# A change to a kernel

A Trainium2 kernel in Tile for eight cores. Each change is traced through the code before it is run; then its result is given, and at the end why.

## The inputs

From the reference program:

~~~python
D_MODEL = 1024
BATCH = 1
SEQ = 512
DEPTH = 2
CHUNK = 64
Q_BLOCK = 128
EPS = 1e-6
NEG = -1e30
H_A = 8
DA_NOPE = 64
DA_ROPE = 32
DA_V = 64
Q_LORA = 256
KV_LORA = 128
ROPE_THETA = 10000.0
H_B = 8
DH_B = 64
B_LEFT_CHUNKS = 8
REL_CLIP_B = 256
H_C = 4
DH_C = 64
H_D = 8
KV_D = 2
DH_D = 64
SWA_WINDOW = 128
D_LEFT_CHUNKS = SWA_WINDOW // CHUNK - 1
N_BUCKETS = 32
T5_MAX_DIST = 1024
N_BRANCH = 4
BRANCH_W = 512
N_EXPERTS = 64
TOP_K = 6
D_EXPERT = 256
D_SHARED = 256
ROUTED_SCALE = 2.5
MOE_BLOCK = 128
kernel_name = "hybrid_chunk_causal_mla_diff_swa_moe"
_drawn_inputs = setup_float32
def setup_float32(seed: int = 0) -> dict:
    key = jax.random.key(0)
    ks = jax.random.split(key, 32)
    L, D = DEPTH, D_MODEL
    f32 = jnp.float32
    def nrm(k, shape, scale):
        return jax.random.normal(k, shape, f32) * scale
    def gain(k, shape):
        return 1.0 + 0.02 * jax.random.normal(k, shape, f32)
    in_cols = sum(_in_sizes())
    return {
        "x": nrm(ks[0], (BATCH, SEQ, D), 1.0),
        "c": nrm(ks[1], (BATCH, D), 1.0),
        "ada_w": nrm(ks[2], (L, D, 6 * D), 0.5 * D ** -0.5),
        "ada_b": nrm(ks[3], (L, 6 * D), 0.02),
        "norm_mix_g": gain(ks[4], (L, D)),
        "norm_ffn_g": gain(ks[5], (L, D)),
        "w_in": nrm(ks[6], (L, D, in_cols), D ** -0.5),
        "q_norm_g": gain(ks[7], (L, Q_LORA)),
        "w_q_up": nrm(ks[8], (L, Q_LORA, H_A * (DA_NOPE + DA_ROPE)), Q_LORA ** -0.5),
        "kv_norm_g": gain(ks[9], (L, KV_LORA)),
        "w_kv_up": nrm(ks[10], (L, KV_LORA, H_A * (DA_NOPE + DA_V)), KV_LORA ** -0.5),
        "rel_bias_b": nrm(ks[11], (L, H_B, CHUNK + REL_CLIP_B), 0.2),
        "diff_lambda": nrm(ks[12], (L, 4, DH_C), 0.1),
        "diff_subln_g": gain(ks[13], (L, 2 * DH_C)),
        "sinks_d": nrm(ks[14], (L, H_D), 0.5),
        "t5_table": nrm(ks[15], (N_BUCKETS, H_C + H_D), 0.2),
        "w_branch": nrm(ks[16], (L, N_BRANCH, BRANCH_W, D), BRANCH_W ** -0.5),
        "w_out": nrm(ks[17], (L, D, D), D ** -0.5),
        "router_w": nrm(ks[18], (L, D, N_EXPERTS), D ** -0.5),
        "router_bias": nrm(ks[19], (L, N_EXPERTS), 0.01),
        "w_shared_gu": nrm(ks[20], (L, D, 2 * D_SHARED), D ** -0.5),
        "w_shared_down": nrm(ks[21], (L, D_SHARED, D), D_SHARED ** -0.5),
        "w_exp_gu": nrm(ks[22], (L, N_EXPERTS, D, 2 * D_EXPERT), D ** -0.5),
        "w_exp_down": nrm(ks[23], (L, N_EXPERTS, D_EXPERT, D), D_EXPERT ** -0.5),
        "final_norm_g": gain(ks[24], (D,)),
    }
def setup_float32(seed=0):
    import zlib
    import numpy as np
    out = dict(_drawn_inputs(seed))
    spreads = {}
    factors = {'q_norm_g': 7.285, 'kv_norm_g': 3.164, 'sinks_d': 8.0, 'final_norm_g': 2.87}
    for name, (base, spread) in spreads.items():
        noise = np.random.default_rng([zlib.crc32(name.encode()), seed]).standard_normal(out[name].shape)
        drawn = base * np.exp(spread * noise) if base else spread * noise
        out[name] = __import__('jax').numpy.asarray(drawn.astype(out[name].dtype))
    for name, factor in factors.items():
        out[name] = (out[name] * factor).astype(out[name].dtype)
    return out
def setup_inputs():
    return {k: jnp.asarray(v).astype(jnp.bfloat16) for k, v in setup_float32(0).items()}
~~~

## The kernel

This version passes the check below. Parts that the changes do not touch are left out, as marked.

~~~python
import math
import numpy as np
import ml_dtypes
import concourse.bass as bass
from concourse import mybir
BF = mybir.dt.bfloat16
HF = mybir.dt.float16
F32 = mybir.dt.float32
I32 = mybir.dt.int32
ACT = mybir.ActivationFunctionType
ALU = mybir.AluOpType
AX = mybir.AxisListType
GROUPS = [list(range(8))]
P = 128
KT = 8
# ... lines 16 to 76 left out
def kernel(tc, ins, outs):
# ... lines 78 to 80 left out
    pid = nc.partition_id()
# ... lines 82 to 85 left out
    with ExitStack() as es:
# ... lines 87 to 89 left out
        wp = es.enter_context(tc.sbuf_pool(name="wp", bufs=1))
        wexp = es.enter_context(tc.sbuf_pool(name="wexp", bufs=4))
        act = es.enter_context(tc.sbuf_pool(name="act", bufs=1))
        big = es.enter_context(tc.sbuf_pool(name="big", bufs=7))
        sm = es.enter_context(tc.sbuf_pool(name="sm", bufs=4))
# ... lines 95 to 98 left out
        def mm(p, l, r, start, stop, **k):
            nc.tensor.matmul(p, l, r, start=start, stop=stop, **k)
        def psa(name="mm"):
            return psA.tile([P, 512], F32, name=name, tag="mm")
        def pst(dtype=HF, name="tp"):
            return psT.tile([P, 1024 if dtype == HF else 512], dtype, name=name, tag="t")
        def big8(name, dtype=HF):
            return big.tile([P, 4096], dtype, name=name, tag="big8")
        def pso(name="o"):
            return psO.tile([P, 512], F32, name=name, tag="o")
        def ctile(key, shape, dtype, src=None, eng=None):
# ... lines 110 to 139 left out
        def load_ada(l):
            ts = []
            src = ins["ada_w"][l].rearrange("(k p) n -> p k n", p=P)
# ... lines 143 to 158 left out
        identh = ldc(nc.gpsimd, "identh", [P, P], HF)
# ... lines 160 to 174 left out
        def win_b(t, l):
            win_seg(t, l, 672, pair * 128 + 1952, 128)
            win_seg(t, l, 800, pair * 128 + 2464, 128)
            win_seg(t, l, 928, pid * 64 + 1440, 64)
            win_seg(t, l, 992, quad * 64 + 4128, 64)
            win_seg(t, l, 1056, pair * 128 + 2976, 128)
        def win_c(t, l):
            for n in (2, 3, 0, 1):
                win_seg(t, l, 1184 + 128 * n, pid * P + (4256 + 1024 * n), 128)
        def win_tile():
            return wp.tile([P, KT, 1696], BF, name="win", tag="win")
        win = win_tile()
        win_a(win, 0)
        onesh = cst.tile([P, P], HF, name="onesh")
        nc.vector.memset(onesh[:], 1.0)
        onesD = cst.tile([P, P], F32, name="onesD")
        nc.vector.memset(onesD[:], 1.0 / 1024)
        def rsqrt(dst, ms, p, n):
            it = sm.tile([P, 64], I32, name="rs_i", tag="rs_i", bufs=2)
            ta = sm.tile([P, 64], F32, name="rs_t", tag="rs_t", bufs=2)
            iv, tv = it[0:p, 0:n], ta[0:p, 0:n]
            nc.vector.tensor_scalar(iv, ms.bitcast(I32), 1, None, ALU.arith_shift_right)
            nc.vector.tensor_scalar(dst.bitcast(I32), iv, -1, 0x5F3759DF, ALU.mult, ALU.add)
            for _ in range(2):
                nc.vector.tensor_tensor(tv, dst, dst, ALU.mult)
                nc.vector.scalar_tensor_tensor(tv, tv, -0.5, ms, ALU.mult, ALU.mult)
                nc.vector.scalar_tensor_tensor(dst, tv, 1.5, dst, ALU.add, ALU.mult)
        xT = act.tile([P, KT, 64], F32, name="xT", tag="xT")
        pt = pst(BF, name="ptx")
        for k in range(KT):
            nc.tensor.transpose(pt[:, k * 64:k * 64 + 64], xtok[:, k * P:k * P + P], ident[0:64, 0:64])
        nc.vector.tensor_copy(xT[:].rearrange("p k t -> p (k t)"), pt[:])
        sh3 = [P, KT, 64]
        for i in range(2):
            pp = psa("f5")
            mm(pp[0:12, 0:384], t5t[:], onehot[:, 384 * i:384 * i + 384], True, True)
            nc.scalar.copy(fsb[:, 384 * i:384 * i + 384], pp[0:12, 0:384])
        F5 = dr.tile([12, 768], BF, name="F5")
        nc.sync.dma_start(out=F5[:], in_=fsb)
        fbs = []
        for l in range(2):
            nc.vector.tensor_copy(rows[l][:, 384:640], rows[l][:, 383:384].to_broadcast([1, 256]))
            fb = dr.tile([1, 640], BF, name=f"fb{l}")
            nc.sync.dma_start(out=fb[:], in_=rows[l])
            fbs.append(fb)
# ... lines 220 to 223 left out
        nc.scalar.activation(th[:], cf[:], ACT.Tanh, scale=0.5)
        nc.vector.scalar_tensor_tensor(th[:], th[:], 1.0, cf[:], ALU.add, ALU.mult)
        nc.vector.tensor_scalar(th[:], th[:], 0.5, None, ALU.mult)
        chl = cst.tile([P, KT, 2], BF, name="chl")
# ... lines 228 to 231 left out
        def do_ada(l, ada_t):
            pm = pso("pmod")
# ... lines 234 to 240 left out
        def ada_exchange(l, mod):
            allm = cst.tile([P, KT, 6], F32, name=f"allm{l}")
            with tc.collective(replica_groups=GROUPS, shared_outs=[allm[:]], sems=1) as cc:
                inc = cc.remote_dma_broadcast_einops(allm[:], mod[:], remote_sem=cc.sems[0], repeat="R p f -> S p R f")
                cc.wait_inc(cc.sems[0], inc, acquire=[allm[:]])
            part = allm[:].rearrange("p r s -> p (r s)").rearrange("p (j k) -> p j k", j=6)
            res = []
            for j, g in ((0, vget(gmix[l])), (3, vget(gffn[l]))):
                G = cst.tile([P, KT], F32, name=f"G{l}_{j}")
                nc.vector.scalar_tensor_tensor(G[:], part[:, j + 1, :], 1.0, g[:], ALU.add, ALU.mult)
                res.append((G, part[:, j, :]))
            g1h = cst.tile([P, KT], F32, name=f"g1h{l}")
            nc.vector.tensor_scalar(g1h[:], part[:, 2, :], 0.5, None, ALU.mult)
            return res, g1h, part[:, 5, :]
        mods = [None, None]
# ... lines 256 to 281 stand in the diff
                inc = cc.remote_dma_broadcast_einops(hall, ho[:, 0], remote_sem=cc.sems[0], repeat="R p k t -> S p k R t")
                cc.wait_inc(cc.sems[0], inc, acquire=[hall])
            nc.vector.tensor_tensor(ho[:, 1], hf[:], ho[:, 0], ALU.subtract)
            return hbuf.rearrange("p (k t) -> p k t", k=KT), ho
        def softmax(pS, W):
            negm = sm.tile([P, 1], F32, name="negm", tag="negm", bufs=8)
            nc.vector.tensor_reduce(negm[:], pS[:, 0:W], axis=AX.X, op=ALU.max, negate=True)
            pr = sm.tile([P, 512], HF, name="prob", tag="prob", bufs=3) if W <= 512 else None
            s = sm.tile([P, 1], F32, name="sum", tag="sum", bufs=8)
            nc.scalar.activation(pr[:, 0:min(W, 512)], pS[:, 0:W], ACT.Exp, bias=negm[:], accum_out=s[:])
            ri = sm.tile([P, 1], F32, name="ri", tag="ri", bufs=8)
            nc.vector.reciprocal(ri[:], s[:])
            return pr, ri
        def transposeP(pr, nb):
            pp = pst(name="ptp")
            for j in range(nb):
                nc.tensor.transpose(pp[:, j * P:j * P + P], pr[:, j * P:j * P + P], identh[:])
            PT = sm.tile([P, 512], HF, name="PT", tag="PT", bufs=3)
            nc.vector.tensor_copy(PT[:, 0:nb * P], pp[:, 0:nb * P])
            return PT
        def load_small1(l, W):
            wqu = wp.tile([P, 2, P], BF, name="wqu", tag="wqu")
            qs = ins["w_q_up"][l].rearrange("(k p) n -> p k n", p=P)
            if l:
                gate(wqu[0:1, 0, 0:1])
            nc.sync.dma_start(out=wqu[:, :, 0:96], in_=qs[:, :, bass.ds(pid * 96, 96)])
            nc.sync.dma_start(out=wqu[:, :, 96:112], in_=qs[:, :, bass.ds(pid * 96 + 80, 16)])
            nc.sync.dma_start(out=wqu[:, :, 112:128], in_=qs[:, :, bass.ds(pid * 96 + 64, 16)])
            wkvu = wp.tile([P, P], BF, name="wkvu", tag="wkvu")
            nc.sync.dma_start(out=wkvu[:], in_=ins["w_kv_up"][l][:, bass.ds(pid * P, P)])
            gqb = wp.tile([P, 3], BF, name="gqb", tag="gqb")
            nc.sync.dma_start(out=gqb[:, 0:2], in_=ins["q_norm_g"][l].rearrange("(k p) -> p k", p=P), allow_slow_non_contiguous=True)
            nc.sync.dma_start(out=gqb[:, 2:3], in_=ins["kv_norm_g"][l].rearrange("(k p) -> p k", p=P), allow_slow_non_contiguous=True)
            W.update(wqu=wqu, wkvu=wkvu, gqb=gqb)
        W0 = {}
        load_small1(0, W0)
        def toep(dst, src_row, start, n):
            base = src_row[:, bass.ds(start, n)] if not isinstance(start, int) else src_row[:, start:start + n]
            ap = bass.AP(tensor=base.tensor, offset=base.offset, ap=[[1, P], [1, n]], runtime_checks=base.runtime_checks)
            nc.sync.dma_start(out=dst, in_=ap)
        diag = ldc(nc.sync, "diag", [P, P], BF)
        maskd = ldc(nc.sync, "maskd", [P, 256], BF)
        nc.sync.dma_start(out=maskc, in_=C["maskc"][:][bass.ds(half, 1)].rearrange("a p n -> (a p) n"))
        toep(w2[:, 768:1024], F5[bass.ds(pid + 4, 1), :], 128, 256)
        toep(w2[:, 0:256], F5[bass.ds(pair, 1), :], half * 128, 256)
        toep(w2[:, 256:768], F5[bass.ds(pair, 1), :], (1 - half) * 128, 512)
        for l in range(2):
            toep(w2b[l], fbs[l][0:1, :], 0, 512)
        biasD = [cst.tile([P, 257], BF, name=f"biasD{l}") for l in range(2)]
        for l in range(2):
            nc.sync.dma_start(out=biasD[l][:, 256:257], in_=ins["sinks_d"][l:l + 1, bass.ds(pid, 1)].partition_broadcast(P).rearrange("p a b -> p (a b)"), allow_slow_non_contiguous=True)
            nc.sync.dma_start(out=lts[l], in_=ins["diff_lambda"][l:l + 1].rearrange("a s d -> a (s d)").partition_broadcast(P).rearrange("p a b -> p (a b)"), allow_slow_non_contiguous=True)
        sgl = [vload(nc.sync, ins["diff_subln_g"][l].rearrange("(p a) -> p a", a=1), 1, f"sg{l}") for l in range(2)]
        ropeq = ldc(nc.sync, "ropeq", [P, 512], F32)
        win_c(win, 0)
        def bias_setup():
            biasC = cst.tile([P, 768], BF, name="biasC")
# ... lines 339 to 343 left out
            for l in range(2):
                lam_init = 0.8 - 0.6 * math.exp(-0.3 * l)
                b = cst.tile([P, 512], BF, name=f"biasB{l}")
                nc.vector.tensor_copy(b[:], w2b[l][:, ::-1])
                nc.vector.tensor_tensor(b[:, 384:512], b[:, 384:512], diag[:], ALU.add)
                biasB.append(b)
# ... lines 350 to 353 left out
                nc.vector.tensor_reduce(ls[:], l2[:], axis=AX.X, op=ALU.add)
                nc.scalar.activation(ls[:], ls[:], ACT.Exp)
                lm = cst.tile([P, 1], F32, name=f"lm{l}")
                nc.vector.tensor_tensor(lm[:], ls[:, 1:2], ls[:, 0:1], ALU.subtract)
                nc.vector.tensor_scalar(lm[:], lm[:], -lam_init, None, ALU.add)
                lamt.append(lm)
                sg = vget(sgl[l])
# ... lines 361 to 375 stand in the diff
            wC = wp.tile([P, 4, P], BF, name="wC", tag="wC")
            wb = ins["w_branch"][l]
            for dst, n in ((wD[0:64], 3), (wD[64:128], 3), (wAB[0:64], 0), (wAB[64:128], 1)):
                nc.sync.dma_start(out=dst, in_=wb[n].rearrange("(h p) d -> p h d", p=64)[:, :, bass.ds(pid * P, P)])
            nc.sync.dma_start(out=wC[:], in_=wb[2].rearrange("(h p) d -> p h d", p=P)[:, :, bass.ds(pid * P, P)])
            W.update(wAB=wAB, wD=wD, wC=wC)
        def load_moe(l, W):
            wr = wp.tile([P, 8, 64], BF, name="wr", tag="wr")
            nc.sync.dma_start(out=wr[:], in_=ins["router_w"][l].rearrange("(k p) n -> p k n", p=P))
            rbias = wp.tile([64, 64], BF, name="rbias", tag="rbias")
            nc.sync.dma_start(out=rbias[:], in_=ins["router_bias"][l:l + 1].partition_broadcast(64).rearrange("p a b -> p (a b)"))
            wsg = wp.tile([P, 8, 64], BF, name="wsg", tag="wsg")
# ... lines 388 to 395 stand in the diff
            gate(wo[0][0:1, 0, 0:1])
            for i in range(2):
                nc.sync.dma_start(out=wo[i][:], in_=ins["w_out"][l][512 * i:512 * i + 512, :].rearrange("(k p) n -> p k n", p=P))
            return wo
        for l in range(2):
            lam_init = 0.8 - 0.6 * math.exp(-0.3 * l)
            (G1, sh1), (G2, sh2) = mods[l][0]
            g1h, g2 = mods[l][1], mods[l][2]
            W = W0 if l == 0 else Wn
            h, ho = norm(G1, sh1)
            wqu, wkvu, gqb = W["wqu"], W["wkvu"], W["gqb"]
            pa = psa("pa")
            for i in range(2):
                for k in range(KT):
                    mm(pa[0:64, 0:416], ho[:, i, k, :], win[:, k, 0:416], i + k == 0, i == 1 and k == KT - 1)
            junk = act.tile([64, 256], F32, name="junk", tag="m0")
            ss2 = sm.tile([64, 2], F32, name="ss2", tag="ss2")
# ... lines 413 to 416 left out
            r2 = sm.tile([64, 2], F32, name="r2", tag="r2")
            rsqrt(r2[:], ss2[:], 64, 2)
            gq = wp.tile([P, 3], F32, name="gq", tag="gq")
            nc.vector.tensor_copy(gq[:], gqb[:])
            lo = act.tile([64, 512], F32, name="lo", tag="dx")
# ... lines 422 to 424 left out
            kr = sm.tile([64, 2, 32], F32, name="kr", tag="kr", bufs=2)
# ... lines 426 to 430 left out
            def proj(c0, name):
                pp = psa(name)
# ... lines 433 to 436 left out
            def job_bdq():
                pp = proj(416, "pBDq")
                T["BDq"] = act.tile([P, 512], HF, name="BDq", tag="BDq")
                nc.scalar.mul(T["BDq"][:], pp[:], 0.125)
                yield
            def job_bdk():
                pp = proj(544, "pBDk")
                T["BDk"] = act.tile([P, 512], HF, name="BDk", tag="BDk")
                nc.scalar.copy(T["BDk"][:], pp[:])
                yield
            def job_cq():
# ... lines 448 to 450 left out
                nc.scalar.mul(cqf[:], pp[:], 0.125)
                nc.vector.tensor_copy(Cq[:, 0:128], cqf[:, bass.ds(half * 128, 128)])
                nc.vector.tensor_copy(Cq[:, 128:256], cqf[:, bass.ds(384 - half * 128, 128)])
                T["Cq"] = Cq
                yield
            def job_ck():
                pp = proj(800, "pCk")
                T["Ck"] = act.tile([P, 512], HF, name="Ck", tag="Ck")
                nc.scalar.copy(T["Ck"][:], pp[:])
                yield
            def job_v():
                T["v"] = act.tile([P, 4, 256], HF, name="v", tag="v")
                for a in range(4):
                    pv = psa("pv")
                    for k in range(KT):
                        mm(pv[:, 0:256], h[:, k, a * P:a * P + P], win[:, k, 928:1184], k == 0, k == KT - 1)
                    nc.scalar.copy(T["v"][:, a, :], pv[:, 0:256])
                    yield
            def job_lora():
                ptl = psa("ptl")
# ... lines 471 to 491 left out
            def y_exchange(dst, src):
                with tc.collective(replica_groups=GROUPS, shared_outs=[dst], sems=1) as cc:
                    inc = cc.remote_dma_broadcast_einops(dst, src[:], remote_sem=cc.sems[0], repeat="R p f -> S p R f")
                    cc.wait_inc(cc.sems[0], inc, acquire=[dst])
            A = {}
            gt = []
            def job_aprep():
# ... lines 499 to 509 left out
                kA = act.tile([P, 2, 512], HF, name="kA", tag="kA")
# ... lines 511 to 528 left out
            def job_b(i):
                W = 128 * (i + 1)
# ... lines 531 to 536 left out
                PT = transposeP(pr, i + 1)
# ... lines 538 to 546 left out
            def job_d(i):
                pS = psa("sD")
                w0 = 0 if i else 128
                W = 257 - w0
# ... lines 551 to 557 left out
                PT = transposeP(pr, nb)
# ... lines 559 to 569 left out
            def job_c(sl):
                W = 256 if sl == 0 else 512
# ... lines 572 to 584 left out
                PT = transposeP(p0, nb)
# ... lines 586 to 599 left out
                nc.tensor.transpose(pT[:, 0:128], oc[:], identh[:])
                nc.scalar.activation(ys2[:, 256 + sl * P:384 + sl * P], pT[:, 0:128], ACT.Copy, scale=subg[l][:])
            def job_a(i):
                qA, kA, vA = A["q"], A["k"], A["v"]
                W = 128 * (i + 1)
                pS = psa("sA")
                for ii, (a0, b0) in enumerate(((0, 0), (0, 1), (1, 0))):
                    mm(pS[:, 0:W], qA[:, a0, i * P:i * P + P], kA[:, b0, 0:W], ii == 0, False)
                mm(pS[:, W - P:W], ident[:], diag[:], False, True)
                pr, ri = softmax(pS, W)
                nc.vector.tensor_scalar(pr[:, 0:W], pr[:, 0:W], ri[:], None, ALU.mult)
                yield
                PT = transposeP(pr, i + 1)
                yield
                if "poA" not in A:
                    A["poA"], A["nA"] = pso("oA"), 0
                A["nA"] += 1
                po = A["poA"]
                for j in range(i + 1):
                    mm(po[0:64, i * P:i * P + P], vA[:, j * 64:j * 64 + 64], PT[:, j * P:j * P + P], j == 0, j == i)
                if A["nA"] == 4:
                    nc.scalar.copy(ys1[0:64, :], po[0:64, :])
# ... lines 622 to 633 left out
            if l == 0:
                load_branch(0, W)
                ada[1] = load_ada(1)
                iota = ldc(nc.sync, "iota", [P, P], HF)
# ... lines 638 to 640 left out
                gfin = vecs(nc.sync, ins["final_norm_g"][:], "gfin")
            load_moe(l, W)
            wAB, wD, wC = W["wAB"], W["wD"], W["wC"]
            wr, rbias, wsg, wsd = W["wr"], W["rbias"], W["wsg"], W["wsd"]
            experts = []
            if l == 1:
                experts += [load_expert(l, 0), load_expert(l, 1)]
# ... lines 648 to 651 left out
            if l == 0:
                mod1 = do_ada(1, ada[1])
            gC, gD, gA, gB = gt
            pD1, pD2 = psa("brD1"), psa("brD2")
# ... lines 656 to 658 left out
            pC = pso("brC")
# ... lines 660 to 668 left out
            pA, pB = psa("brA"), psa("brB")
            for rr in range(8):
                mm(pA[:], wAB[0:64, rr, :], y1[0:64, rr, :], rr == 0, rr == 7)
                mm(pB[:], wAB[64:128, rr, :], y1[64:128, rr, :], rr == 0, rr == 7)
            nc.vector.scalar_tensor_tensor(m[0][:], gA[:], 1.0, pA[:], ALU.add, ALU.mult)
            nc.vector.tensor_tensor(m[0][:], m[0][:], m[2][:], ALU.add)
            nc.vector.scalar_tensor_tensor(m[1][:], gB[:], 1.0, pB[:], ALU.add, ALU.mult)
            mg = act.tile([P, 512], HF, name="mg", tag="BDq")
            nc.vector.tensor_tensor(mg[:], m[0][:], m[1][:], ALU.add)
            mo = act.tile([P, KT, 64], HF, name="mo", tag="BDk")
# ... lines 679 to 684 stand in the diff
                    mm(px[d // 4][:, (d % 4) * 64:(d % 4) * 64 + 64], wo[k // 4][:, k % 4, d * P:d * P + P], mo[:, k, :], k == 0, k == KT - 1)
            def x_add(p, g):
                for i in range(2):
                    xv = xT[:, 4 * i:4 * i + 4, :]
                    dx = act.tile([P, 4, 64], F32, name="dx", tag="dx")
                    nc.vector.tensor_tensor(dx[:], p[i][:, 0:256].rearrange("p (k t) -> p k t", t=64), g[:, 4 * i:4 * i + 4].unsqueeze(2).to_broadcast([P, 4, 64]), ALU.mult)
                    nc.vector.tensor_tensor(xv, xv, dx[:], ALU.add)
            x_add(px, g1h)
            if l == 0:
                experts.append(load_expert(l, 0, hold=True))
            h2, ho = norm(G2, sh2)
            pl = pso("plog")
            for i in range(2):
                for k in range(KT):
                    mm(pl[0:64, 0:64], ho[:, i, k, :], wr[:, k, :], i + k == 0, i == 1 and k == KT - 1)
            sc = act.tile([64, 64], F32, name="scores", tag="scores")
            nc.scalar.activation(sc[:], pl[0:64, 0:64], ACT.Tanh, scale=0.5)
# ... lines 702 to 704 left out
            t8 = sm.tile([64, 8], F32, name="t8", tag="t8")
            nc.vector.max(out=t8[:], in_=sel[:])
            gates = act.tile([64, 64], F32, name="gates", tag="gates")
            gs = sm.tile([64, 1], F32, name="gs", tag="gs")
# ... lines 709 to 713 left out
            with tc.collective(replica_groups=GROUPS, shared_outs=[gown[:]], sems=1) as cc:
                inc = cc.remote_dma_broadcast_einops(gown[:], gsend[:], remote_sem=cc.sems[0], rearrange="R p (S e) -> S p R e", sizes={"e": 8})
                cc.wait_inc(cc.sems[0], inc, acquire=[gown[:]])
            while len(experts) < 4:
                experts.append(load_expert(l, len(experts), hold=True))
            if l == 0:
                win = win_tile()
                Wn = {}
# ... lines 722 to 741 stand in the diff
            g128 = sm.tile([P, 32], F32, name="g128", tag="g128", bufs=1)
            nc.vector.tensor_copy(g128[:], pgt[:, 0:32])
            mask = sm.tile([P, 32], HF, name="mask", tag="mask", bufs=1)
            nc.vector.tensor_scalar(mask[:], g128[:], 0.0, None, ALU.is_gt)
            mbig = sm.tile([P, 32], F32, name="mbig", tag="mbig", bufs=1)
            nc.vector.tensor_scalar(mbig[:], mask[:], -8192.0, 8192.0, ALU.mult, ALU.add)
            pc = pso("pcum")
            mm(pc[:, 0:32], trih[:], mask[:], True, False, skip_group_check=True)
            for a in range(1, 4):
                mm(pc[:, 8 * a:32], onesh[:], mask[:, 0:32 - 8 * a], False, a == 3, skip_group_check=True)
            pcn = pso("pcnt")
            for a in range(4):
                mm(pcn[:, 0:8], onesh[:], mask[:, 8 * a:8 * a + 8], a == 0, a == 3)
            pos = sm.tile([P, 32], F32, name="pos", tag="pos", bufs=1)
            nc.vector.tensor_tensor(pos[:], pc[:, 0:32], mbig[:], ALU.add)
            cnt = sm.tile([1, 11], I32, name="cnt", tag="cnt", bufs=1)
            Am = big8("Am")[:].rearrange("p (a e s) -> p a e s", a=4, e=8)
            for e in range(8):
                for a in range(4):
                    nc.vector.tensor_scalar(Am[:, a, e, :], iota[:], pos[:, 8 * a + e:8 * a + e + 1], None, ALU.is_equal)
            cb = sm.tile([P, 8], F32, name="cb", tag="cb", bufs=1)
            nm = sm.tile([P, 4], F32, name="nm", tag="nm", bufs=1)
            eq = sm.tile([P, 3, 8], F32, name="eq", tag="eq", bufs=1)
            nc.vector.tensor_copy(cb[:], pcn[:, 0:8])
            nc.vector.tensor_reduce(nm[:, 0:1], cb[:], axis=AX.X, op=ALU.max)
            nc.vector.tensor_scalar(eq[:, 0], cb[:], nm[:, 0:1], None, ALU.is_equal)
# ... lines 768 to 774 stand in the diff
            nc.vector.tensor_copy(cnt[:, 8:10], nm[0:1, 0:2])
            nc.vector.tensor_copy(cnt[:, 10:11], nm[0:1, 3:4])
            pgo = sm.tile([P, 2, 4], F32, name="pgo", tag="pgo", bufs=1)
            pgm = sm.tile([P, 2, 4, 8], F32, name="pgm", tag="pgm", bufs=1)
            nc.vector.tensor_tensor(pgm[:, 0], pos[:].rearrange("p (a e) -> p a e", a=4), eq[:, 0:1].to_broadcast([P, 4, 8]), ALU.mult)
            nc.vector.tensor_tensor(pgm[:, 1], g128[:].rearrange("p (a e) -> p a e", a=4), eq[:, 0:1].to_broadcast([P, 4, 8]), ALU.mult)
            nc.vector.tensor_reduce(pgo[:], pgm[:], axis=AX.X, op=ALU.add)
            off = sm.tile([P, 1], F32, name="off", tag="off", bufs=1)
            nc.vector.tensor_scalar(off[:], nm[:, 0:1], 128.0, None, ALU.is_le)
            nc.vector.scalar_tensor_tensor(off[:], nm[:, 3:4], 0.5, off[:], ALU.is_gt, ALU.add)
            nc.vector.tensor_scalar(off[:], off[:], 8192.0, -128.0, ALU.mult, ALU.add)
            nc.vector.tensor_scalar(pgo[:, 0], pgo[:, 0], off[:], None, ALU.add)
            am9 = act.tile([P, 4, P], HF, name="am9", tag="m0")
            for a in range(4):
                nc.vector.tensor_scalar(am9[:, a, :], iota[:], pgo[:, 0, a:a + 1], None, ALU.is_equal)
            Xg = [None, None]
            for b in range(2):
                Xg[b] = big8(f"Xg{b}")[:].rearrange("p (k e s) -> p k e s", k=KT, e=4)
                for k in range(KT):
                    pp = psa("pgat")
                    for a in range(4):
                        mm(pp[:], htok[:, a, k * P:k * P + P], Am[:, a, 4 * b:4 * b + 4, :], a == 0, a == 3)
                    if b == 0 or k % 2 == 0:
# ... lines 798 to 807 stand in the diff
                    for k in range(4):
                        for a in range(4):
                            mm(pp[:, k * P:k * P + P], htok[:, a, (4 * k2 + k) * P:(4 * k2 + k) * P + P], am[:, a, :], a == 0, a == 3)
# ... lines 811 to 825 stand in the diff
                    for k in range(KT):
                        mm(pp[:, m4 * P:m4 * P + P], wgu[:, k, m4 * P:m4 * P + P], xs(k), k == 0, k == KT - 1)
                tt = sm.tile([P, 256], F32, name="tt", tag="tt", bufs=2)
                nc.scalar.activation(tt[:], pp[:, 0:256], ACT.Tanh, scale=0.5)
                nc.vector.scalar_tensor_tensor(tt[:], tt[:], 1.0, pp[:, 0:256], ALU.add, ALU.mult)
# ... lines 831 to 846 stand in the diff
                    wgu, wdn = experts[e]
                    ae = gateup(wgu, lambda k, e=e: Xg[e // 4][:, k, e % 4, :])
                    if e < 4:
                        experts.append(load_expert(l, e + 4))
                    if e == 4:
                        eidx = nc.sync.value_load(cnt[0:1, 9:10], min_val=0, max_val=7)
                        experts.append(load_expert(l, eidx))
# ... lines 854 to 908 stand in the diff
                with tc.collective(replica_groups=GROUPS, shared_outs=[yr[:, i]], sems=1) as cc:
                    inc = cc.remote_dma_broadcast_einops(yr[:, i], ysb[:, i].rearrange("p s k t -> p s (k t)"), remote_sem=cc.sems[0], rearrange="R p S f -> S p R f")
# ... lines 911 to 916 stand in the diff
        gf = vget(gfin)
        hf = norm_r(gf)
        fo = act.tile([64, 1024], BF, name="fo", tag="v")
        for i in range(2):
            pf = psa("pf")
            for k in range(4):
                nc.tensor.transpose(pf[0:64, k * P:k * P + P], hf[:, 4 * i + k, :], identf[:])
            (nc.scalar.copy if i else nc.vector.tensor_copy)(fo[:, 512 * i:512 * i + 512], pf[0:64, :])
        fall = wp.tile([64, 8, 1024], BF, name="fall", tag="win")
# ... lines 926 to 929 left out
~~~

## The check

Each version is built for the chip and then run in the instruction-level simulator with its race detector on. The run must end, and the outputs must be finite and agree with the reference within bounds. A version can fail by a data race, a semaphore race, a deadlock, NaN or inf, wrong values, a read of memory that it has not written, or a refusal by the build. The simulator fills memory that was never written with NaN and refuses most reads of bytes that still belong to an earlier tile. Tile gives a tile its slot at its first write; tiles of one tag take their slots in the order in which the code first writes them, while other ready work may be reordered; a deadlock over slots is found when the kernel is built.

## Change 1, to the kernel above

~~~diff
--- before.py
+++ after.py
@@ -256,26 +256,32 @@
         mods[0] = ada_exchange(0, do_ada(0, ada[0]))
         def gate(ap):
             nc.gpsimd.memset(ap, 0.0)
+        def warm(n):
+            pw = pso("warm")
+            for _ in range(n):
+                mm(pw[:], identh[:], onesh[:, 0:1].to_broadcast([P, 512]), True, True)
         def norm_r(G):
             sq = act.tile([P, KT, 64], F32, name="sq", tag="sq")
             nc.scalar.activation(sq[:], xT[:], ACT.Square)
             hf = act.tile([P, KT, 64], F32, name="hf", tag="hf")
             nc.vector.tensor_tensor(hf[:], xT[:], G[:].unsqueeze(2).to_broadcast(sh3), ALU.mult)
+            warm(6)
             s1 = sm.tile([P, 64], F32, name="s1", tag="s1", bufs=1)
             nc.vector.tensor_reduce(s1[:], sq[:].rearrange("p k t -> p t k"), axis=AX.X, op=ALU.add)
             pr = pso("pr")
             mm(pr[:, 0:64], onesD[:], s1[:], True, True)
             ms = sm.tile([P, 64], F32, name="ms", tag="ms", bufs=1)
             nc.vector.tensor_scalar(ms[:], pr[:, 0:64], EPS, None, ALU.add)
+            warm(14)
             r = sm.tile([P, 64], F32, name="r", tag="r", bufs=1)
             rsqrt(r[:], ms[:], P, 64)
             nc.vector.tensor_tensor(hf[:], hf[:], r[:].unsqueeze(1).to_broadcast(sh3), ALU.mult)
             return hf
         def norm(G, sh):
             hf = norm_r(G)
+            ho = act.tile([P, 2, KT, 64], HF, name="ho", tag="ho")
+            nc.vector.tensor_tensor(ho[:, 0], hf[:], sh.unsqueeze(2).to_broadcast(sh3), ALU.add)
             nc.vector.tensor_tensor(hf[:], hf[:], sh.unsqueeze(2).to_broadcast(sh3), ALU.add)
-            ho = act.tile([P, 2, KT, 64], HF, name="ho", tag="ho")
-            nc.scalar.copy(ho[:, 0], hf[:])
             hbuf = big8("hall")[:]
             hall = hbuf.rearrange("p (k r t) -> p k r t", r=8, k=KT)
             with tc.collective(replica_groups=GROUPS, shared_outs=[hall], sems=1) as cc:
@@ -361,15 +367,15 @@
                 nc.vector.tensor_scalar(sg[:], sg[:], 1.0 - lam_init, None, ALU.mult)
                 subg.append(sg)
             return biasB, biasC, lamt, subg
-        def load_expert(l, e, tiles=None, hold=False):
-            t, d = tiles or (wexp.tile([P, KT, 512], BF, name="wgu", tag="wgu", bufs=4), wexp.tile([P, 2, 1024], BF, name="wdn", tag="wdn", bufs=4))
+        def load_expert(l, e, hold=False):
+            t, d = (wexp.tile([P, KT, 512], BF, name="wgu", tag="wgu", bufs=4), wexp.tile([P, 2, 1024], BF, name="wdn", tag="wdn", bufs=4))
             if hold:
                 gate(t[0:1, 0, 0:1])
             src = ins["w_exp_gu"][l, e] if isinstance(e, int) else ins["w_exp_gu"][l][bass.ds(e, 1)].rearrange("a d n -> (a d) n")
             nc.sync.dma_start(out=t[:], in_=src.rearrange("(k p) n -> p k n", p=P))
             src = ins["w_exp_down"][l, e] if isinstance(e, int) else ins["w_exp_down"][l][bass.ds(e, 1)].rearrange("a d n -> (a d) n")
             nc.sync.dma_start(out=d[:], in_=src.rearrange("(k p) n -> p k n", p=P))
-            return t, d
+            return t, [d[:, 0, :], d[:, 1, :]]
         def load_branch(l, W):
             wAB = wp.tile([P, 8, P], BF, name="wAB", tag="wAB")
             wD = wp.tile([P, 8, P], BF, name="wD", tag="wD")
@@ -388,8 +394,8 @@
             sg_src = ins["w_shared_gu"][l].rearrange("(k p) n -> p k n", p=P)
             nc.sync.dma_start(out=wsg[:, :, 0:32], in_=sg_src[:, :, bass.ds(pid * 32, 32)])
             nc.sync.dma_start(out=wsg[:, :, 32:64], in_=sg_src[:, :, bass.ds(pid * 32 + 256, 32)])
-            wsd = wp.tile([32, 1024], BF, name="wsd", tag="wsd")
-            nc.sync.dma_start(out=wsd[:], in_=ins["w_shared_down"][l][bass.ds(pid * 32, 32), :])
+            wsd = wp.tile([P, 1024], BF, name="wsd", tag="wsd")
+            nc.sync.dma_start(out=wsd[96:128, :], in_=ins["w_shared_down"][l][bass.ds(pid * 32, 32), :])
             W.update(wr=wr, rbias=rbias, wsg=wsg, wsd=wsd)
         def load_wo(l):
             wo = [wexp.tile([P, 4, 1024], BF, name="wo", tag="wgu", bufs=4) for _ in range(2)]
@@ -679,6 +685,7 @@
             with tc.collective(replica_groups=GROUPS, shared_outs=[mo[:]], sems=1) as cc:
                 inc = cc.remote_dma_broadcast_einops(mo[:], mg[:], remote_sem=cc.sems[0], rearrange="R p (S f) -> S p R f", sizes={"f": 64})
                 cc.wait_inc(cc.sems[0], inc, acquire=[mo[:]])
+            warm(10)
             px = [psa("pxo"), psa("pxo")]
             for d in range(KT):
                 for k in range(KT):
@@ -722,20 +729,12 @@
                 win_a(win, 1)
                 win_b(win, 1)
                 win_c(win, 1)
-                mods[1] = ada_exchange(1, mod1)
             htok = big8("htok")[:].rearrange("p (a d) -> p a d", a=4)
             for a in range(4):
                 pt = pst(name="pth")
                 for k in range(KT):
                     nc.tensor.transpose(pt[:, k * P:k * P + P], h2[:, k, a * P:a * P + P], identh[:])
                 nc.scalar.copy(htok[:, a, :], pt[:])
-            psg = psa("psg")
-            for k in range(KT):
-                mm(psg[0:64, :], wsg[:, k, :], h2[:, k, :], k == 0, k == KT - 1)
-            st_ = act.tile([32, 512], F32, name="st_", tag="sq")
-            su = act.tile([32, 512], F32, name="su", tag="dx")
-            nc.scalar.activation(st_[:], psg[0:32, :], ACT.Tanh, scale=0.5)
-            nc.scalar.mul(su[:], psg[32:64, :], 0.5)
             pgt = pso("pgt")
             mm(pgt[:, 0:32], identw[:, 64:192], gown[:, 0::2, :], True, False)
             mm(pgt[:, 0:32], identw[:, 0:128], gown[:, 1::2, :], False, True)
@@ -768,7 +767,7 @@
             nc.vector.tensor_tensor(eq[:, 1], eq[:, 0], iota[:, 0:8], ALU.mult)
             nc.vector.tensor_scalar(eq[:, 2], cb[:], 128.0, None, ALU.is_gt)
             nc.vector.tensor_reduce(nm[:, 1:3], eq[:, 1:3], axis=AX.X, op=ALU.add)
-            nc.vector.tensor_scalar(nm[:, 3:4], nm[:, 0:1], 256.0, None, ALU.is_gt)
+            nc.vector.tensor_scalar(nm[:, 3:4], nm[:, 0:1], 224.0, None, ALU.is_gt)
             nc.vector.scalar_tensor_tensor(nm[:, 3:4], nm[:, 2:3], 1.5, nm[:, 3:4], ALU.is_gt, ALU.add)
             nc.vector.tensor_scalar(nm[:, 1:2], nm[:, 1:2], 7.0, None, ALU.min)
             nc.vector.tensor_copy(cnt[:, 0:8], cb[0:1, :])
@@ -798,10 +797,19 @@
                         nc.scalar.copy(Xg[b][:, k, :, :], pp[:].rearrange("p (e s) -> p e s", e=4))
                     else:
                         nc.vector.tensor_copy(Xg[b][:, k, :, :], pp[:].rearrange("p (e s) -> p e s", e=4))
-                if b == 0:
-                    nc.vector.scalar_tensor_tensor(st_[:], st_[:], 1.0, psg[0:32, :], ALU.add, ALU.mult)
-                    aS = act.tile([32, 512], HF, name="aS", tag="gate3")
-                    nc.vector.tensor_tensor(aS[:], st_[:], su[:], ALU.mult)
+            y9 = W["wsd"]
+            ag9 = act.tile([P, 512], HF, name="ag9", tag="m3")
+            psg = psa("psg")
+            for k in range(KT):
+                mm(psg[0:64, :], wsg[:, k, :], h2[:, k, :], k == 0, k == KT - 1)
+            st_ = act.tile([P, 512], F32, name="st_", tag="sq")
+            su = act.tile([P, 512], F32, name="su", tag="dx")
+            nc.scalar.activation(st_[96:128, :], psg[0:32, :], ACT.Tanh, scale=0.5)
+            nc.scalar.copy(su[96:128, :], psg[0:32, :])
+            nc.vector.scalar_tensor_tensor(st_[96:128, :], st_[96:128, :], 1.0, su[96:128, :], ALU.add, ALU.mult)
+            su2 = act.tile([P, 512], F32, name="su2", tag="hf")
+            nc.scalar.mul(su2[96:128, :], psg[32:64, :], 0.5)
+            nc.vector.tensor_tensor(ag9[96:128, :], st_[96:128, :], su2[96:128, :], ALU.mult)
             def gather1(am, xr):
                 for k2 in range(2):
                     pp = psa("pgr")
@@ -811,15 +819,17 @@
                     (nc.scalar.copy if k2 else nc.vector.tensor_copy)(xr[:, 4 * k2:4 * k2 + 4, :], pp[:].rearrange("p (k s) -> p k s", k=4))
             x9 = act.tile([P, KT, P], HF, name="x9", tag="qA")
             gather1(am9, x9)
+            ysb = big8("ysb")[:].rearrange("p (i s k t) -> p i s k t", i=2, s=8, k=4)
+            nc.gpsimd.memset(ysb, 0.0)
             AgT = big8("AgT")[:].rearrange("p (e t) -> p e t", e=8)
-            def scatter_mat(dst, src):
+            def scatter_mat(dst, src, n=P):
                 pt = pst(name="ptA")
                 for a in range(4):
                     ap, gc = src(a)
                     ag = sm.tile([P, P], HF, name="ag", tag="ag", bufs=4)
                     nc.vector.tensor_scalar(ag[:], ap, gc, None, ALU.mult)
                     nc.tensor.transpose(pt[:, a * P:a * P + P], ag[:], identh[:])
-                nc.vector.tensor_copy(dst, pt[:, 0:512])
+                nc.vector.tensor_copy(dst[0:n], pt[0:n, 0:512])
             def gateup(wgu, xs):
                 pp = psa("pgu")
                 for m4 in range(4):
@@ -831,16 +841,44 @@
                 ae = sm.tile([P, 256], HF, name="ae", tag="ae", bufs=2)
                 nc.vector.tensor_tensor(ae[:], tt[:], pp[:, 256:512], ALU.mult)
                 return ae
-            def down(wdn, ae, dst):
+            def down(wdn, ae, dst, n=P):
                 for hf2 in range(2):
                     py = pso("pdn")
                     for k in range(2):
-                        mm(py[:], ae[:, k * P:k * P + P], wdn[:, k, hf2 * 512:hf2 * 512 + 512], k == 0, k == 1)
-                    (nc.scalar.copy if hf2 else nc.vector.tensor_copy)(dst[:, hf2 * 512:hf2 * 512 + 512], py[:])
+                        mm(py[:], ae[:, k * P:k * P + P], wdn[k][:, hf2 * 512:hf2 * 512 + 512], k == 0, k == 1)
+                    (nc.scalar.copy if hf2 else nc.vector.tensor_copy)(dst[0:n, hf2 * 512:hf2 * 512 + 512], py[0:n])
+            if l == 0:
+                mods[1] = ada_exchange(1, mod1)
+            many = nc.values_load(cnt[0:1, 10:11], min_val=0, max_val=2)
+            with tc.If(many > 0):
+                wgu = big8("wgx", BF)[:].rearrange("p (k n) -> p k n", k=KT)
+                wd = [act.tile([P, 1024], BF, name="wdx0", tag="kA"), act.tile([P, 1024], BF, name="wdx1", tag="ho")]
+                for e in range(8):
+                    ne = nc.values_load(cnt[0:1, e:e + 1], min_val=0, max_val=512)
+                    with tc.If(ne > 128):
+                        nc.sync.dma_start(out=wgu, in_=ins["w_exp_gu"][l, e].rearrange("(k p) n -> p k n", p=P))
+                        for k in range(2):
+                            nc.sync.dma_start(out=wd[k][:], in_=ins["w_exp_down"][l, e][P * k:P * k + P, :])
+                        for rd in range(1, 4):
+                            with tc.If(ne > 128 * rd):
+                                pr_ = sm.tile([P, 32], F32, name="posr", tag="posr", bufs=1)
+                                nc.vector.tensor_scalar(pr_[:], pos[:], -128.0 * rd, None, ALU.add)
+                                am = sm.tile([P, 4, P], HF, name="amr", tag="prob", bufs=3)
+                                for a in range(4):
+                                    nc.vector.tensor_scalar(am[:, a, :], iota[:], pr_[:, 8 * a + e:8 * a + e + 1], None, ALU.is_equal)
+                                xr = act.tile([P, KT, P], HF, name="xr", tag="hf")
+                                gather1(am, xr)
+                                agr = sm.tile([P, 512], HF, name="agr", tag="PT", bufs=3)
+                                scatter_mat(agr[:], lambda a: (am[:, a, :], g128[:, 8 * a + e:8 * a + e + 1]))
+                                ae = gateup(wgu, lambda k: xr[:, k, :])
+                                yr_ = act.tile([P, 1024], HF, name="yrr", tag="sq")
+                                down(wd, ae, yr_[:])
+                                for mt in range(8):
+                                    py = psa("pyr")
+                                    mm(py[:], yr_[:, mt * P:mt * P + P], agr[:], True, True)
+                                    yv = ysb[:, mt // 4, :, mt % 4, :]
+                                    nc.vector.tensor_tensor(yv, yv, py[:].rearrange("p (s t) -> p s t", s=8), ALU.add)
             Y = [None, None]
-            y9 = act.tile([P, 1024], HF, name="y9", tag="kA")
-            ag9 = act.tile([P, 512], HF, name="ag9", tag="m3")
-            ysb = None
             prev = None
             for e in range(10):
                 if e < 8:
@@ -854,55 +892,28 @@
                         if l == 0:
                             load_small1(1, Wn)
                             load_branch(1, Wn)
-                    scatter_mat(AgT[:, e, :], lambda a, e=e: (Am[:, a, e, :], g128[:, 8 * a + e:8 * a + e + 1]))
+                    for f in (2 * e, 2 * e + 1):
+                        if f < 8:
+                            scatter_mat(AgT[:, f, :], lambda a, f=f: (Am[:, a, f, :], g128[:, 8 * a + f:8 * a + f + 1]))
                 elif e == 8:
                     wgu, wdn = experts[e]
                     ae = gateup(wgu, lambda k: x9[:, k, :])
-                    scatter_mat(ag9[:], lambda a: (am9[:, a, :], pgo[:, 1, a:a + 1]))
+                    scatter_mat(ag9, lambda a: (am9[:, a, :], pgo[:, 1, a:a + 1]), 96)
                 if prev is not None:
                     pe, pw, pae = prev
                     if pe == 8:
-                        down(pw, pae, y9[:])
+                        down(pw, pae, y9, 96)
                     else:
                         if pe % 4 == 0:
                             Y[pe // 4] = big8(f"Y{pe // 4}")[:].rearrange("p (e d) -> p e d", e=4)
                         down(pw, pae, Y[pe // 4][:, pe % 4, :])
                 prev = (e, wdn, ae) if e < 9 else None
-            ysb = big8("ysb")[:].rearrange("p (i s k t) -> p i s k t", i=2, s=8, k=4)
-            nc.gpsimd.memset(ysb, 0.0)
-            many = nc.values_load(cnt[0:1, 10:11], min_val=0, max_val=2)
-            with tc.If(many > 0):
-                wx = (wexp.tile([P, KT, 512], BF, name="wgu", tag="wgu", bufs=4), wexp.tile([P, 2, 1024], BF, name="wdn", tag="wdn", bufs=4))
-                for e in range(8):
-                    ne = nc.values_load(cnt[0:1, e:e + 1], min_val=0, max_val=512)
-                    with tc.If(ne > 128):
-                        wgu, wdn = load_expert(l, e, wx)
-                        for rd in range(1, 4):
-                            with tc.If(ne > 128 * rd):
-                                pr_ = sm.tile([P, 32], F32, name="posr", tag="posr", bufs=1)
-                                nc.vector.tensor_scalar(pr_[:], pos[:], -128.0 * rd, None, ALU.add)
-                                am = sm.tile([P, 4, P], HF, name="amr", tag="prob", bufs=3)
-                                for a in range(4):
-                                    nc.vector.tensor_scalar(am[:, a, :], iota[:], pr_[:, 8 * a + e:8 * a + e + 1], None, ALU.is_equal)
-                                xr = act.tile([P, KT, P], HF, name="xr", tag="hf")
-                                gather1(am, xr)
-                                agr = sm.tile([P, 512], HF, name="agr", tag="PT", bufs=3)
-                                scatter_mat(agr[:], lambda a: (am[:, a, :], g128[:, 8 * a + e:8 * a + e + 1]))
-                                ae = gateup(wgu, lambda k: xr[:, k, :])
-                                yr_ = act.tile([P, 1024], HF, name="yrr", tag="sq")
-                                down(wdn, ae, yr_[:])
-                                for mt in range(8):
-                                    py = psa("pyr")
-                                    mm(py[:], yr_[:, mt * P:mt * P + P], agr[:], True, True)
-                                    yv = ysb[:, mt // 4, :, mt % 4, :]
-                                    nc.vector.tensor_tensor(yv, yv, py[:].rearrange("p (s t) -> p s t", s=8), ALU.add)
             yr = big8("yr")[:].rearrange("p (i r f) -> p i r f", i=2, r=8)
             for i in range(2):
                 for mt in range(4 * i, 4 * i + 4):
                     py = psa("py")
-                    mm(py[:], wsd[:, mt * P:mt * P + P], aS[:], True, False)
                     for e in range(8):
-                        mm(py[:], Y[e // 4][:, e % 4, mt * P:mt * P + P], AgT[:, e, :], False, False)
+                        mm(py[:], Y[e // 4][:, e % 4, mt * P:mt * P + P], AgT[:, e, :], e == 0, False)
                     mm(py[:], y9[:, mt * P:mt * P + P], ag9[:], False, True)
                     yv = ysb[:, i, :, mt % 4, :]
                     nc.vector.tensor_tensor(yv, yv, py[:].rearrange("p (s t) -> p s t", s=8), ALU.add)
@@ -911,6 +922,8 @@
                     cc.wait_inc(cc.sems[0], inc, acquire=[yr[:, i]])
             pz = [psa("pz"), psa("pz")]
             for i in range(2):
+                if i:
+                    warm(8)
                 for k in range(KT):
                     mm(pz[i][:, 0:256], identh[:], yr[:, i, k, :], k == 0, k == KT - 1)
             x_add(pz, g2)
~~~

### Trace

1. Hunks in order.
 - `warm(n)`: PE matmuls into a `pso` bank (tag "o"); called in `norm_r` (6 and 14), before `px` (10) and before `pz[1]` (8).
 - `norm`: `ho[:, 0]` now from VectorE, written before the in-place add on `hf`.
 - `load_expert`: no `tiles`; the down weights come back as two APs.
 - `wsd`: [32,1024] becomes [P,1024], loaded into rows 96:128.
 - `ada_exchange(1, mod1)` moves later. The `psg` block moves behind `Xg` and lands on partitions 96:128 (tags "sq", "dx", "hf", "m3").
 - Threshold 256 becomes 224.
 - `ysb` (big8) and its memset move up; `scatter_mat` and `down` take `n`.
 - The overflow `If` moves before the expert loop, with `wgx` (big8) and `wdx0`/`wdx1` (tags "kA", "ho").
 - `AgT` is filled two experts per trip; `y9` is `W["wsd"]`; the final sum loses its `wsd`/`aS` matmul.

2. `warm`: are the operands written and legal? `identh` is loaded and `onesh` memset before the first `norm`. Both are HF. The broadcast gives a [128,512] moving operand with step 0; the output is 512 fp32 = 2048 B, one bank. Each matmul has start and stop set, so nothing accumulates, and nobody reads `pw`. Only TensorE touches it, and matmuls complete in program order by the Trainium skill's TensorE page.

3. Could `warm` starve tag "o"? The number of `psO` buffers is in left-out lines. In `norm_r`, `warm(6)` ends before `pr` is written, and `pr` is last read by the `ms` operation, which the code places before `warm(14)`. Even one slot would cycle. At `warm(10)`, `pC` has gone into `mg`, which `mo` depends on. At `warm(8)` the last "o" tiles are the `pdn` ones, already evacuated by `down`. No cycle here.

4. `ho[:, 0] = hf + sh`, then `hf += sh`, then `ho[:, 1] = hf - ho[:, 0]`. The first reads the old `hf`; the second writes it after, both on VectorE and both accesses tracked. The value is the same sum rounded to HF.

5. `load_expert` callers: `experts[e]` unpacks to `wgu, wdn`, and `down` uses `wdn[k][:, ...]`, which fits two APs of [128,1024] and also `wd[k]` tiles. The only caller that passed `tiles` was the removed `wx` block. Tag "wgu" loses one allocation, so its rotation is not tightened.

6. Shared expert partitions. `psg[0:32]` goes through ScalarE to `st_[96:128]` and to `su[96:128]`; `psg[32:64]` to `su2[96:128]`. Starts 0, 32 and 96 are quadrant boundaries with 32 rows each; the earlier code already moved 32:64 to 0:32. The VectorE operations then take `st_`/`su` and `st_`/`su2`, all starting at partition 96, so the different-quadrant hang of the Trainium skill's VectorE page does not arise. The arithmetic: (tanh+1)·g, times 0.5u, as before.

7. Tags for these: "sq" last held `sq` of `norm`, 2 KiB, done; "dx" last held `x_add`'s `dx`, with `lo` already 2 KiB wide; "hf" last held `hf`, whose last reader is the `ho[:, 1]` subtraction. `su2` is 2 KiB against 2 KiB. Only rows 96:128 are written, and only those are read. No growth.

8. Is all of `y9`/`ag9` written before the final matmul over 128 rows? `wsd[96:128]` by DMA; `y9[0:96]` by `down(pw, pae, y9, 96)` at e=9, halves 0:512 and 512:1024. `ag9[96:128]` by the shared product; `ag9[0:96]` by `scatter_mat(..., 96)` at e=8. All 128 rows have a writer. Dtypes: `y9` BF against `ag9` HF; the earlier `wsd` × `aS` matmul mixed BF and HF the same way. Routed overflow rows are rounded to BF, a modest loss.

9. Do 96 rows suffice? Flag `nm[:,3]` is set for max > 224 or for two experts above 128. Otherwise the overflow is at most 224−128 = 96, slots 0..95. With max 224 the last slot is 95, which is copied. With 225, `off` adds 8192, so `am9` is empty and `many` is 1, taking the `If` with rounds 1..3. The counts agree.

10. big8 slots (7), in first-write order: `hall` of norm 2, `htok`, `Am`, `Xg0`, `Xg1`, `ysb`, then `wgx` inside the `If`, then `AgT` at e=0, `Y0` at e=1, `Y1` at e=5, `yr`. Is there a wait nobody can end? At `wgx` the six before it are at most live, and h2's last readers, the `psg` matmuls, stand earlier, so a seventh slot serves. `AgT` takes h2's slot or `wgx`'s after the `If`. `Y0` takes `htok`'s or `wgx`'s, whose last readers are in the `If`. For `Y1`, `Am` is free after f=7 at e=3, and `Xg0` after `gateup` of e=3. `yr` follows the whole loop with `Am`, `Xg0`, `Xg1` free. Left-out big8 users, if any, belong to earlier phases. No slot cycle.

11. `AgT` trips: e=0 writes 0,1; e=1 writes 2,3; e=2 writes 4,5; e=3 writes 6,7; e≥4 none. All eight are written before `py`. `Am` is read by nothing later.

12. The `If`: it reads `cnt`, whose columns 0:8, 8:10 and 10:11 are copied before. `pos`, `g128`, `htok`, `ysb` (memset whole by GpSimd, in SBUF) are written earlier. `wgx` is 8×512 BF in 4096 elements; `wdx0` and `wdx1` are 2 KiB in "kA" (2×512 HF) and "ho" (2×8×64 HF). "ho" was last read by `plog` and the `hall` broadcast. "hf" (`xr`) follows `su2`, "sq" (`yrr`) follows `st_`. Each nested branch loads weights before `gateup` and `down`. No collective sits inside, so cores that branch differently still meet at the same exchanges.

13. Loop names: `wgu`, `ae` set in the `If` are rebound by `experts[e]` and `gateup`. `prev` starts at None after it. At e=9 only `down` for pe=8 runs.

14. `ada_exchange` moved: does anything need `mods[1]` sooner? Its first read is at l=1. It stays between the `gown` and `yr` collectives on every core. The pool of `mod` is in left-out lines; its life now spans "qA" and "m3" first writes too, which cannot be checked in print.

15. Final `py`: the start is now `e == 0`, stop on the `y9` matmul, so one group of nine over 512 columns. `yv += py` onto the memset or `If` result. For l=1, `load_moe` rewrites "wsd" only after layer 0's `py` reads release it.

16. Weighing: no printed line yields an unordered access, an unwritten read or a slot cycle. The riskiest new access is `y9` sharing `wsd`, closed by the DMA to `wsd[96:128, :]` together with `dst[0:n, ...]` at n=96 and the 224 threshold. The remaining doubt lies in unseen pools. A pass is forecast.

Verdict before the run: it passes the check (chance of passing: 81 in 100).

### Result

The version passed the check.

## Why change 1 passed

A near version deadlocked:

~~~text
concourse.bass_interp.DeadlockException: Deadlock detected!
Tile wgu_1658 (needed by I-1657, BassTileConditionalBlock from kernel.py::853) is waiting for a slot of tag 'wgu' (without tag= or offset=, a tile's tag is its name) of pool 'wexp' (bufs=4); all of that tag's slots are held by wgu_1225, wgu_1318, wgu_1323, wgu_1328.
If the tiles on a line above must be live at the same time, raise bufs= for their tag or give some of them another tag.
Core 0, ins I-4941, InstMatmult from kernel.py::100 deadlocked waiting for instruction I-2478, InstMatmult from kernel.py::100 to start in instruction I-4941
[cut]
~~~

From that version to this one (the hunks that bear on the fault; 5 others are left out):

~~~diff
--- before.py
+++ after.py
@@ -852,9 +852,12 @@
             many = nc.values_load(cnt[0:1, 10:11], min_val=0, max_val=2)
             with tc.If(many > 0):
-                wx = (wexp.tile([P, KT, 512], BF, name="wgu", tag="wgu", bufs=4), wexp.tile([P, 2, 1024], BF, name="wdn", tag="wdn", bufs=4))
+                wgu = big8("wgx", BF)[:].rearrange("p (k n) -> p k n", k=KT)
+                wd = [act.tile([P, 1024], BF, name="wdx0", tag="kA"), act.tile([P, 1024], BF, name="wdx1", tag="ho")]
                 for e in range(8):
                     ne = nc.values_load(cnt[0:1, e:e + 1], min_val=0, max_val=512)
                     with tc.If(ne > 128):
-                        wgu, wdn = load_expert(l, e, wx)
+                        nc.sync.dma_start(out=wgu, in_=ins["w_exp_gu"][l, e].rearrange("(k p) n -> p k n", p=P))
+                        for k in range(2):
+                            nc.sync.dma_start(out=wd[k][:], in_=ins["w_exp_down"][l, e][P * k:P * k + P, :])
                         for rd in range(1, 4):
                             with tc.If(ne > 128 * rd):
~~~

The easiest place to break was the overflow block, which now stands before the expert loop and needs room for one more set of expert weights. There, four experts are already loaded and none is consumed: `while len(experts) < 4:` fills all of tag "wgu" (`bufs=4`), and the first `gateup(wgu, ...)` that frees a slot comes after the `If`.

The near version wrote `wx = (wexp.tile(... tag="wgu", bufs=4), ...)` inside that block. Its message says the BassTileConditionalBlock waits for `wgu_1658` while `wgu_1225, wgu_1318, wgu_1323, wgu_1328` hold every slot; these are experts 0 to 3, the four that are loaded and still unread there. The block is scheduled as a unit and the slots' readers stand behind it: the loop's `gateup` writes a tile of tag "mm", as `gather1` inside the block does, so it cannot go first, and nothing ends the wait. The rule, that same-tag tiles are first written in code order and a slot is freed only after its readers, is from the tool's behaviour; the message shows the four held slots.

Here `wgu = big8("wgx", BF)` and `act` tags "kA" and "ho" are used. Live big8 tiles there are htok, Am, Xg0, Xg1 and ysb, so wgx is the sixth of 7; h2's last readers, the psg matmuls, stand earlier. The readers of "kA" and "ho" also precede.

In the kernel before the change the same `wx` followed the loop, after `gateup` of experts 0 to 8, which protected it. Nothing was run on a chip.

The trace in hindsight. The forecast was right. Steps 10 and 12 decided it: they find a free slot for `wgx` and prior last readers for "ho", while for "kA" step 12 gives only the size and not the readers, which are the `job_a` matmuls; step 5 sees that "wgu" loses an allocation, without saying that all four slots are full at the `If`. Recounted: 224−128 = 96 rows, nine matmuls in the final group, 2 KiB each for `wdx0` and `wdx1`. Step 9 is loose in one detail: a count of 225 takes the `If` but runs only round 1, since rounds 2 and 3 need more than 256 and 384. Steps 3 (the `psO` count, and `pC` reaching `mg`) and 14 (the pool of `mod`) rested on left-out lines; the pass settles that neither blocks the build or races in the simulator.

To carry over. When a conditional block is moved ahead of a loop, list for each tag it allocates which tiles hold the slots at that point and whether their last readers stand before the block or behind it.
